# A change to a kernel

A Trainium2 kernel in raw Bass. Each change is traced through the code before it is run; then its result is given, and at the end why.

## The inputs

From the reference program:

~~~python
D_MODEL = 1024
BATCH = 1
SEQ = 512
DEPTH = 2
DEC_BATCH = 8
DEC_SEQ = 4
PAST_LEN = 2048
PAGE_SIZE = 128
N_MIXERS = 2
N_ATTN_LAYERS = (DEPTH + 1) // 2
N_CONV_LAYERS = DEPTH // 2
HEAD_DIM = 64
N_HEADS = D_MODEL // HEAD_DIM
N_KV_HEADS = 4
GQA_GROUP = N_HEADS // N_KV_HEADS
WINDOW = 128
BLOCK = WINDOW
WIN_BUF = min(WINDOW, PAST_LEN)
CONV_WIDTH = 31
D_CONV = D_MODEL
N_GROUPS = 4
EXPERTS_PER_GROUP = 8
N_EXPERTS = N_GROUPS * EXPERTS_PER_GROUP
TOP_K_IN_GROUP = 2
D_EXPERT = D_MODEL // 4
EPS = 1e-6
NEG_INF = -1e30
kernel_name = 'hybrid_swa_sink_conformer_hmoe_step'
_drawn_inputs = setup_inputs
def setup_inputs(seed: int = 0) -> dict:
    key = jax.random.key(seed)
    ks = jax.random.split(key, 32)
    f32 = jnp.float32
    def nrm(k, shape, scale):
        return jax.random.normal(k, shape, f32) * scale
    qkv_out = (N_HEADS + 2 * N_KV_HEADS) * HEAD_DIM
    return {
        'x_prompt': nrm(ks[0], (BATCH, SEQ, D_MODEL), 1.0),
        'x_sample': nrm(ks[1], (DEC_BATCH, DEC_SEQ, D_MODEL), 1.0),
        'cache_k': nrm(ks[2], (N_ATTN_LAYERS, DEC_BATCH, WIN_BUF, N_KV_HEADS, HEAD_DIM), 1.0),
        'cache_v': nrm(ks[3], (N_ATTN_LAYERS, DEC_BATCH, WIN_BUF, N_KV_HEADS, HEAD_DIM), 1.0),
        'state_conv': nrm(ks[4], (N_CONV_LAYERS, DEC_BATCH, CONV_WIDTH - 1, D_CONV), 1.0),
        'w_qkv': nrm(ks[5], (N_ATTN_LAYERS, D_MODEL, qkv_out), D_MODEL ** -0.5),
        'w_o': nrm(ks[6], (N_ATTN_LAYERS, N_HEADS * HEAD_DIM, D_MODEL), (N_HEADS * HEAD_DIM) ** -0.5),
        'attn_sinks': nrm(ks[7], (N_ATTN_LAYERS, N_HEADS), 0.5),
        'w_pw1': nrm(ks[8], (N_CONV_LAYERS, D_MODEL, 2 * D_CONV), D_MODEL ** -0.5),
        'b_pw1': nrm(ks[9], (N_CONV_LAYERS, 2 * D_CONV), 0.02),
        'w_dw': nrm(ks[10], (N_CONV_LAYERS, CONV_WIDTH, D_CONV), CONV_WIDTH ** -0.5),
        'b_dw': nrm(ks[11], (N_CONV_LAYERS, D_CONV), 0.02),
        'conv_ln_g': 1.0 + nrm(ks[12], (N_CONV_LAYERS, D_CONV), 0.02),
        'conv_ln_b': nrm(ks[13], (N_CONV_LAYERS, D_CONV), 0.02),
        'w_pw2': nrm(ks[14], (N_CONV_LAYERS, D_CONV, D_MODEL), D_CONV ** -0.5),
        'b_pw2': nrm(ks[15], (N_CONV_LAYERS, D_MODEL), 0.02),
        'norm_mix_g': 1.0 + nrm(ks[16], (DEPTH, D_MODEL), 0.02),
        'norm_ffn_g': 1.0 + nrm(ks[17], (DEPTH, D_MODEL), 0.02),
        'w_group_router': nrm(ks[18], (DEPTH, D_MODEL, N_GROUPS), D_MODEL ** -0.5),
        'b_group_router': nrm(ks[19], (DEPTH, N_GROUPS), 0.01),
        'w_expert_router': nrm(ks[20], (DEPTH, D_MODEL, N_EXPERTS), D_MODEL ** -0.5),
        'b_expert_router': nrm(ks[21], (DEPTH, N_EXPERTS), 0.01),
        'w_gate': nrm(ks[22], (DEPTH, N_EXPERTS, D_MODEL, D_EXPERT), D_MODEL ** -0.5),
        'w_up': nrm(ks[23], (DEPTH, N_EXPERTS, D_MODEL, D_EXPERT), D_MODEL ** -0.5),
        'w_down': nrm(ks[24], (DEPTH, N_EXPERTS, D_EXPERT, D_MODEL), D_EXPERT ** -0.5),
        'final_norm_g': 1.0 + nrm(ks[25], (D_MODEL,), 0.02),
    }
def setup_inputs(seed=0):
    import zlib
    import numpy as np
    out = dict(_drawn_inputs(seed))
    spreads = {}
    factors = {}
    for name, (base, spread) in spreads.items():
        noise = np.random.default_rng([zlib.crc32(name.encode()), seed]).standard_normal(out[name].shape)
        drawn = base * np.exp(spread * noise) if base else spread * noise
        out[name] = jnp.asarray(drawn.astype(out[name].dtype))
    for name, factor in factors.items():
        out[name] = (out[name] * factor).astype(out[name].dtype)
    return out
~~~

## The kernel

This version passes the check below. Parts that the changes do not touch are left out, as marked.

~~~python
from contextlib import ExitStack
import numpy as np
import concourse.bass as bass
from concourse import mybir
from concourse.alu_op_type import AluOpType as ALU
F32 = mybir.dt.float32
F32R = mybir.dt.float32r
I32 = mybir.dt.int32
U32 = mybir.dt.uint32
ACT = mybir.ActivationFunctionType
AX_X = mybir.AxisListType.X
ds = bass.ds
P = 128
D = 1024
KT = D // P
NP, NB, NQ = 512, 8, 4
NS = NB * NQ
T = NP + NS
TH = T // 2
NT = 5
H, HKV, DH = 16, 4, 64
G4 = H // HKV
WIN = 128
CW = 31
HIST = CW - 1
SEG = HIST + NQ
UW = HIST + NP + NB * SEG
# ... lines 28 to 40 left out
V_MIX, V_FFN, V_BA, V_BG, V_BDW, V_LNG, V_LNB, V_BPW2, V_DW = 0, 2, 4, 5, 6, 7, 8, 9, 10
NV = V_DW + CW
PE_TAPS = 3
ACT_TAPS = 8
END_TAPS = 10
assert ACT_TAPS % 4 == 0
def rows_of(t):
    return P if t < 4 else NS
class Steps:
    def __init__(self, eng, sem, start=0):
        self.eng, self.sem, self.start, self.n = eng, sem, start, 0
# ... lines 52 to 61 left out
def after(eng, sem, n):
    if not (isinstance(n, int) and n <= 0):
        eng.wait_ge(sem, n)
def settle(eng, sem):
    eng.sem_inc(sem, 1)
def hybrid_step(nc, x_prompt, x_sample, cache_k, cache_v, state_conv, w_qkv, w_o, attn_sinks,
# ... lines 68 to 72 left out
    def sb(name, shape, dt=F32):
        return ctx.enter_context(nc.sbuf_tensor(name, shape, dt))
    in_use = []
    def sem(name):
        in_use.append(nc.alloc_semaphore(name))
        return in_use[-1]
# ... lines 79 to 82 left out
    with ctx:
        ps = ctx.enter_context(nc.psum_tensor("ps", [P, 8, 512], F32))
        x_T = sb("x_T", [P, KT, T])
        at = {}
# ... lines 87 to 92 left out
        areaA = sb("areaA", [P, KT * T])
        at["B"] = nc.sbuf_base
        areaB = sb("areaB", [P, KT * UW])
# ... lines 96 to 99 left out
        ident = sb("ident", [P, P])
        ones = sb("ones", [P, P])
        before = sb("before", [P, P])
        slot_no = sb("slot_no", [P, CAP])
        chan = sb("chan", [P, KT, NV])
# ... lines 105 to 115 left out
        def halves(name, shape, area, first=0):
# ... lines 117 to 123 left out
        eps_col = small[:, 0:1]
# ... lines 125 to 130 left out
        NK = WIN + NS
# ... lines 132 to 135 left out
        half = lambda a: a.rearrange("p (c t) -> p c t", c=2)
# ... lines 137 to 146 left out
        def first_columns(sp, name, w, at):
            columns_landed[name] = [nc.alloc_semaphore(f"{name}_weights_landed{s}") for s in range(2)]
            for s in range(2):
                sp.dma_start(wring[:, s], columns(w, at[s])).then_inc(columns_landed[name][s], 16)
# ... lines 151 to 158 left out
        def load_down(sp, l, e, s):
            sp.dma_start(ring_down(s), rows_by_partition(w_down, l, e)).then_inc(down_landed[l][s], 16)
        w_q = w_qkv[0][:, 0:1024].rearrange("(k p) (m a i c) -> m a i p k c", p=P, m=2, a=2, i=G4)
        def attention_stage():
            x_in = areaS[:, :].rearrange("p (t d) -> p t d", t=NT)
            vals = areaA[0:NV, 0:D]
            x_high = halves("mix_x_high", [P, KT, T], "h_T")
            x_low = halves("mix_x_low", [P, KT, T], "C")
            v_halves = halves("v_halves", [P, 2, KT, 256], "ring", 8256)
            o_high = halves("o_high", [P, KT, T], "ring", 13888)
            o_low = halves("o_low", [P, KT, T], "S")
            w = w_halves_A
            junk = scratch[:, 12352:13376]
            sq = areaB[:, 0:2 * T].rearrange("p (b t) -> p b t", b=2)
# ... lines 173 to 186 left out
            s_probs = h_flat[:, NB * NK:2 * NB * NK].rearrange("p (b s) -> p b s", b=NB)
            s_p_T = h_flat[:, 2560:3584].rearrange("p (b r) -> p b r", b=NB)
# ... lines 189 to 199 left out
                                axis=1).astype(np.float32)
            pick_dram = nc.inline_tensor(pick, "head_pick").ap()
# ... lines 202 to 207 stand in the diff
            w_high = [sem(f"mix_w_high{s}") for s in range(2)]
            w_ready = [sem(f"mix_w_ready{s}") for s in range(2)]
# ... lines 210 to 212 left out
            squared, rooted, inverted, diag_ready = sem("mix_squared"), sem("mix_rooted"), sem("mix_inverted"), sem("mix_diag_ready")
# ... lines 214 to 219 left out
            scored, top_step, topped, exped = sem("scored"), sem("top_step"), sem("topped"), sem("exped")
            sunk, sunk_exped, totalled, norm_step, normed = sem("sunk"), sem("sunk_exped"), sem("totalled"), sem("norm_step"), sem("normed")
            inv_step = sem("inv_step")
            probs_turned, probs_kept, mixed = sem("probs_turned"), sem("probs_kept"), sem("mixed")
            o_high_done, o_ready = sem("o_high_done"), sem("o_ready")
            s_scored, s_step, s_shifted, s_exped = sem("sample_scored"), sem("sample_step"), sem("sample_shifted"), sem("sample_exped")
            s_turned, s_new_turned, s_kept, s_new_kept = sem("sample_turned"), sem("sample_new_turned"), sem("sample_kept"), sem("sample_new_kept")
            s_mixed, s_normed = sem("sample_mixed"), sem("sample_normed")
            s_o_turned, s_o_kept, s_o_high, s_o_ready = sem("sample_o_turned"), sem("sample_o_kept"), sem("sample_o_high"), sem("sample_o_ready")
            added = [sem(f"w_o_added{s}") for s in range(2)]
# ... lines 230 to 233 left out
            score_bank = lambda a, n: ps[:, 2 + a, (n % 2) * 256:(n % 2 + 1) * 256]
            turned_bank = lambda n: ps[:, 4 + n % 2, :].rearrange("p (a c q) -> p a c q", a=2, c=2)
# ... lines 236 to 242 stand in the diff
            landed_by = lambda i: 32 * min(i // 2 + 1, 5) + 64 * max(i // 2 - 4, 0)
            def load_weights(sp, i):
# ... lines 245 to 249 left out
                elif i < Q0:
                    src = columns(w_qkv[0], 1024 + i * P)
                    for a in range(2):
                        sp.dma_start(wring[:, s, 4 * a:4 * a + 4], src[:, 4 * a:4 * a + 4]).then_inc(w_landed[s], 16)
# ... lines 254 to 258 left out
            with nc.Block() as block:
                @block.sync
                def _(sp):
                    for t in range(NT):
                        src = x_prompt2[t * P:(t + 1) * P, :] if t < 4 else x_sample2
                        sp.dma_start(x_in[0:rows_of(t), t, :], src).then_inc(x_landed[t], 16)
# ... lines 265 to 276 left out
                    for new, old in ((k_sample, cache_k), (v_sample, cache_v)):
                        sp.dma_start(new[0, :, 0:WIN - NQ].rearrange("b s g d -> b s (g d)"),
                                     old[0, :, NQ:WIN].rearrange("b s g d -> b s (g d)")).then_inc(kv_stored, 16)
# ... lines 280 to 352 left out
                    a.wait()
# ... lines 354 to 363 stand in the diff
                        if t >= 3:
                            pe.wait_ge(x_kept, t - 2)
                        for k in range(KT):
                            mm = pe.transpose(ps[:, b + k // 4, (k % 4) * P:(k % 4) * P + r],
                                              x_in[0:r, t, k * P:(k + 1) * P], ident[0:r, 0:r])
                        mm.then_inc(x_turned, 1)
                    TERMS = ((0, x_high), (0, x_low), (1, x_high))
                    def project(i, bank, ks, cs=(0, 1)):
                        s = i % 2
                        for k in ks:
                            for which, x in TERMS:
                                for c in cs:
                                    mm = pe.matmul(ps[:, bank + c, 0:TH], w[:, s, which, k, :], x[:, k, c * TH:(c + 1) * TH],
                                                   start=(k == 0 and which == 0 and x is x_high), stop=(k == KT - 1 and which == 1))
                        return mm
                    pe.wait_ge(x_ready, 3)
# ... lines 380 to 385 stand in the diff
                    pe.wait_ge(w_ready[1], 1)
                    project(1, 0, range(KT)).then_inc(projected[1], 1)
                    pe.wait_ge(diag_ready, NT)
                    pe.wait_ge(vals_kept, 1)
# ... lines 390 to 428 left out
                    def score(j, hf):
# ... lines 430 to 434 left out
                        for n in (2 * hf, 2 * hf + 1):
                            for a in range(2):
                                lo = DH * a
# ... lines 438 to 440 left out
                    def turn(j, n):
                        pe.wait_ge(normed, 4 * j + n + 1)
                        after(pe, probs_kept, 4 * j + n - 1)
                        for a in range(2):
                            for c in halves_of(n):
                                mm = pe.transpose(turned_bank(n)[:, a, c, :], probs[:, j % 2, n, a, c * P:(c + 1) * P], ident[:, :])
                        mm.then_inc(probs_turned, 1)
                    def mix(j, n):
                        pe.wait_ge(probs_kept, 4 * j + n + 1)
                        if n == 0:
                            after(pe, o_ready, j)
                            if j == 0:
                                pe.wait_ge(sink_ready, 5)
                        for c in halves_of(n):
                            for a in range(2):
                                g = 2 * (j // 4) + a
                                mm = pe.matmul(ps[DH * a:DH * a + DH, 6, n * P:(n + 1) * P], v_rows[:, n - 1 + c, g * DH:(g + 1) * DH],
                                               p_T[:, (4 * j + n) % 3, a, c, :], start=(c == halves_of(n)[0]), stop=(c == 1))
                        mm.then_inc(mixed, 1)
                    def sample_scores():
                        pe.wait_ge(q_kept, 8)
                        pe.wait_ge(k_kept, 2)
                        for b in range(NB):
                            for new in range(2):
                                for g in range(HKV):
                                    lo, m = DH * (g % 2), g // 2
                                    q = s_q_new[lo:lo + DH, b].rearrange("p k t -> p (k t)")
                                    keys = k_T[lo:lo + DH, m, NP:T] if new else s_keys_T[lo:lo + DH, b, m, :]
                                    at = slice(WIN, NK) if new else slice(0, WIN)
# ... lines 470 to 481 stand in the diff
                    def sample_mix():
                        pe.wait_ge(s_kept, 1)
                        pe.wait_ge(s_new_kept, 1)
                        pe.wait_ge(vcache_landed, 16)
                        for new in range(2):
                            for b in range(NB):
                                for g in range(HKV):
                                    out = ps[32 * g:32 * g + 32, 7, b * DH:(b + 1) * DH]
                                    rows = s_pn_T[:, b, 32 * g:32 * g + 32] if new else s_p_T[:, b, 32 * g:32 * g + 32]
                                    vals = v_rows[0:NS, 4, g * DH:(g + 1) * DH] if new else s_val_rows[:, b, g * DH:(g + 1) * DH]
                                    mm = pe.matmul(out, rows, vals, start=(new == 0 and b == 0), stop=(new == 1 and b == NB - 1))
                        mm.then_inc(s_mixed, 1)
# ... lines 494 to 500 stand in the diff
                        nxt = Q0 + j + 1
                        score(j, 0)
                        if j >= 2:
                            mix(j - 2, 3)
# ... lines 505 to 513 left out
                        if j >= 1:
                            mix(j - 1, 0)
                            turn(j - 1, 2)
                        if j < 7:
                            project(nxt, 0, range(4, KT)).then_inc(projected[nxt % 2], 1)
                        if j >= 1:
# ... lines 520 to 558 stand in the diff
                        back(n, 1).then_inc(projected[n % 2], 1)
                    for n in range(2, KT):
                        back(n, 0)
                        back(n, 1).then_inc(projected[n % 2], 1)
# ... lines 563 to 565 left out
                @block.scalar
                def _(act):
# ... lines 568 to 574 stand in the diff
                        nc.scalar.activation(x_T[:, :, t * P:t * P + r],
                                             ps[:, b:b + 2, :].rearrange("p b (k t) -> p (b k) t", t=P)[:, :, 0:r],
                                             ACT.Copy).then_inc(x_kept, 1)
                    def x_highs(t):
                        r = rows_of(t)
                        act.wait_ge(x_gain_done, t + 1)
                        nc.scalar.activation(x_high[:, :, t * P:t * P + r], x_gained[:, t % 2, :, 0:r], ACT.Copy).then_inc(x_high_done, 1)
                    def high(i):
# ... lines 583 to 585 left out
                        nc.scalar.activation(w[:, s, 0], wring[:, s], ACT.Copy).then_inc(w_high[s], 1)
# ... lines 587 to 595 left out
                    nc.scalar.activation(v_halves[:, 0], w_v, ACT.Copy).then_inc(v_high, 1)
# ... lines 597 to 602 left out
                    nc.scalar.activation(rstd_cols, ssq, ACT.Sqrt, scale=1.0 / D, bias=eps_col).then_inc(rooted, 1)
                    act.wait_ge(spread, 1)
                    nc.scalar.activation(rstd_row[:, 0:NP], ps[:, 6, :], ACT.Copy).then_inc(rstd_kept, 1)
                    nc.scalar.activation(rstd_row[:, NP:T], ps[:, 7, 0:NS], ACT.Copy).then_inc(rstd_kept, 1)
                    for t in range(NT):
                        r = rows_of(t)
                        act.wait_ge(v_projected, t + 1)
                        nc.scalar.activation(v_rows[0:r, t, :], ps[0:r, 2 + t % 2, 0:256], ACT.Copy,
                                             scale=rstd_cols[0:r, t:t + 1]).then_inc(v_kept, 1)
# ... lines 612 to 615 left out
                    for r in range(4):
                        act.wait_ge(keys_turned, r + 1)
                        nc.scalar.activation(s_keys_T[:, 2 * r:2 * r + 2].rearrange("p b m s -> p (b m s)"), ps[:, 6 + r % 2, :],
                                             ACT.Copy).then_inc(keys_kept, 1)
                    def exps(j, hf):
                        act.wait_ge(topped, 2 * j + hf + 1)
# ... lines 622 to 629 left out
                    def sink_exps(j):
                        act.wait_ge(sunk, j + 1)
                        nc.scalar.activation(gap[:, j % 2], gap[:, j % 2], ACT.Exp, scale=0.125).then_inc(sunk_exped, 1)
                    def keep(j, n):
# ... lines 634 to 637 left out
                        nc.scalar.activation(p_T[:, i % 3, :, c:2, :], turned_bank(n)[:, :, c:2, :], ACT.Copy).then_inc(probs_kept, 1)
                    def keep_out_high(j):
                        act.wait_ge(mixed, 4 * j + 4)
                        nc.scalar.activation(o_high[:, j, 0:NP], ps[:, 6, :], ACT.Copy).then_inc(o_high_done, 1)
# ... lines 642 to 655 left out
                    for b in range(NB):
                        if b == 0:
                            act.wait_ge(s_shifted, 2)
                        nc.scalar.activation(s_probs[:, b, :], s_probs[:, b, :], ACT.Exp, scale=0.125, bias=s_nbias[:, b:b + 1],
                                             accum_out=s_total[:, b:b + 1]).then_inc(s_exped, 1)
                        if b in (2, 4):
                            keep(7, (b - 2) // 2)
# ... lines 663 to 672 stand in the diff
                        if n + 2 < KT:
                            high(O0 + n + 2)
                        act.wait_ge(added[n % 2], n // 2 + 1)
                        if n >= 2:
                            act.wait_ge(summed, n - 1)
# ... lines 678 to 686 stand in the diff
                        after(v, x_ready, t - 1)
                        v.tensor_tensor(x_gained[:, t % 2, :, 0:r], x_T[:, :, t * P:t * P + r],
                                        chan[:, :, V_MIX:V_MIX + 1].to_broadcast([P, KT, r]), ALU.mult).then_inc(x_gain_done, 1)
                    def x_lows(t):
                        r = rows_of(t)
                        v.wait_ge(x_high_done, t + 1)
                        at = slice(t * P, t * P + r)
# ... lines 694 to 700 left out
                    for t in range(1, NT):
                        gain(t)
                        x_lows(t - 1)
                        if t == 3:
# ... lines 705 to 710 stand in the diff
                    v.reciprocal(rstd_cols, rstd_cols).then_inc(inverted, 1)
                    v.wait_ge(inverted, 1)
                    for t in range(NT):
                        r = rows_of(t)
# ... lines 715 to 723 left out
                    def keep_q(j):
# ... lines 725 to 727 left out
                        v.tensor_tensor(half(q_T[:, j % 2, :]), ps[:, 0:2, 0:TH], half(rstd_row[:, :]), ALU.mult).then_inc(norm_step, 1)
                        v.wait_ge(norm_step, j + 1)
                        v.tensor_copy(s_q_new[:, :, j, :], q_T[:, j % 2, NP:T].rearrange("p (b t) -> p b t", b=NB)).then_inc(q_kept, 1)
                    def tops(j, hf):
# ... lines 732 to 745 left out
                        v.tensor_scalar(nbias[:, j % 2, c], top[:, j % 2, c], -0.125, None, ALU.mult).then_inc(topped, 1)
                    def sink_gap(j):
                        v.tensor_tensor(gap[:, j % 2], sinks[:, j, :], top[:, j % 2], ALU.subtract).then_inc(sunk, 1)
                    def normalise(j):
# ... lines 750 to 753 left out
                        v.reciprocal(inv[:, j % 2], total[:, j % 2]).then_inc(inv_step, 1)
# ... lines 755 to 760 left out
                    def keep_out_low(j):
                        v.wait_ge(o_high_done, j + 1)
                        v.tensor_tensor(o_low[:, j, 0:NP], ps[:, 6, :], o_high[:, j, 0:NP].bitcast(F32), ALU.subtract).then_inc(o_ready, 1)
# ... lines 764 to 774 left out
                    v.tensor_copy(ks_out, ps[0:NS, 7, 256:512]).then_inc(k_kept, 1)
# ... lines 776 to 791 left out
                    for b in range(0, NB, 3):
                        n = min(3, NB - b)
                        rows = ps[:, (0, 1, 7)[b // 3], 0:n * NK].rearrange("p (b s) -> p b s", s=NK)
                        s.done(v.tensor_tensor(s_probs[:, b:b + n, :], rows, s_bias[:, b:b + n, :], ALU.add))
                    s.wait()
                    s.link(v.tensor_reduce(s_top, s_probs, AX_X, ALU.max))
# ... lines 798 to 818 stand in the diff
                        v.tensor_copy(s_o[lo:lo + DH, 4 * m:4 * m + 4, :].rearrange("p i (b t) -> p i b t", t=NQ),
                                      rows.rearrange("p b (i t) -> p i b t", i=G4)).then_inc(s_o_kept, 1)
                    v.wait_ge(s_o_high, 1)
# ... lines 822 to 828 stand in the diff
                        if n == 3:
                            v.wait_ge(route_landed[0], 64)
                            v.tensor_tensor(w_route[:, :, :], w_route[:, :, :], chan[:, :, V_FFN:V_FFN + 1].to_broadcast([P, KT, NR]),
                                            ALU.mult).then_inc(route_scaled[0], 1)
        std, rstd = areaS[:, 0:T], areaS[:, T:2 * T]
        def norm_stage(name, prefetch=None):
            sq = areaS[:, 2 * T:4 * T].rearrange("p (b t) -> p b t", b=2)
            squared, used, rooted = sem(name + "_squared"), sem(name + "_used"), sem(name + "_rooted")
            with nc.Block() as block:
# ... lines 838 to 842 left out
                def _(act):
                    for k in range(KT):
                        if k >= 2:
                            act.wait_ge(used, k - 1)
                        nc.scalar.activation(sq[:, k % 2, :], x_T[:, k, :], ACT.Square).then_inc(squared, 1)
                    act.wait_ge(used, KT)
                    nc.scalar.activation(half(std), ps[:, 0:2, 0:TH], ACT.Sqrt, scale=1.0 / D,
                                         bias=eps_col).then_inc(rooted, 1)
                    act.wait_ge(rooted, 1)
# ... lines 852 to 870 left out
        class Columns:
# ... lines 872 to 878 left out
            def high(self, act, s, n):
                act.wait_ge(self.landed[s], self.step * n + self.step)
                after(act, self.projected[s], n)
                nc.scalar.activation(self.w[:, s, 0], wring[:, s], ACT.Copy).then_inc(self.high_ready[s], 1)
# ... lines 883 to 911 left out
        def project_back_stage(name, w, w_halves, operand, norm, offset, l, rows_stored, stores):
            sq = areaB[:, 0:2 * T].rearrange("p (b t) -> p b t", b=2)
# ... lines 914 to 916 left out
            added = [sem(f"{name}_added{s}") for s in range(2)]
            squared, summed = sem(f"{name}_squared"), sem(f"{name}_summed")
            inverted, scaled, out = sem(f"{name}_inverted"), sem(f"{name}_scaled"), sem(f"{name}_operand_ready")
            route_landed[l], route_scaled[l] = sem(f"route_weights_landed{l}"), sem(f"route_weights_scaled{l}")
            with nc.Block() as block:
# ... lines 922 to 940 left out
                def _(pe):
# ... lines 942 to 948 stand in the diff
                        cols.multiply(pe, s, 0, first=s == 0)
                    def turn(n):
                        for s in range(2):
                            pe.wait_ge(added[s], n)
                            cols.multiply(pe, s, n)
                            sums(2 * n + s - 2, s, isinstance(n, int) and n == 1 and s == 0, False)
# ... lines 955 to 960 left out
                def _(v):
                    if norm:
                        v.reciprocal(ln_std, ln_std).then_inc(inverted, 1)
                    if norm:
                        v.wait_ge(inverted, 1)
                    def scale(k):
                        v.tensor_tensor(operand[:, k, :], operand[:, k, :], ln_std, ALU.mult).then_inc(scaled, 1)
                    cols.x_lows(v, operand, scale if norm else None)
                    def add(n, last):
                        for s in range(2):
# ... lines 971 to 974 left out
                            v.scalar_tensor_tensor(xs, ps[:, 2 * s:2 * s + 2, 0:TH], off, xs,
                                                   ALU.add, ALU.add).then_inc(added[s], 1)
# ... lines 977 to 985 left out
                def _(act):
                    cols.high(act, 0, 0)
                    for k in range(KT):
                        if norm:
                            act.wait_ge(scaled, k + 1)
                            nc.scalar.activation(operand[:, k, :], operand[:, k, :], ACT.Silu,
                                                 scale=chan[:, k, V_LNG:V_LNG + 1], bias=chan[:, k, V_LNB:V_LNB + 1]).then_inc(out, 1)
# ... lines 993 to 995 left out
                    def square(n, first, last):
                        for s in range(2):
                            if not last:
                                cols.high(act, s, n + 1)
                            act.wait_ge(added[s], n + 1)
# ... lines 1001 to 1008 left out
        def conv_stage():
# ... lines 1010 to 1017 left out
            inverted, scaled = sem("mix1_inverted"), sem("mix1_scaled")
# ... lines 1019 to 1231 left out
        def layernorm_stage():
# ... lines 1233 to 1239 left out
            sq = areaS[:, 2048:2048 + 2 * T].rearrange("p (b t) -> p b t", b=2)
            centred, squared, summed = sem("ln_centred"), sem("ln_squared"), sem("ln_summed")
            rooted = sem("ln_rooted")
            with nc.Block() as block:
# ... lines 1244 to 1274 left out
                def _(act):
                    for k in range(KT):
# ... lines 1277 to 1279 left out
                        nc.scalar.activation(sq[:, k % 2, :], c_T[:, k, :], ACT.Square).then_inc(squared, 1)
                    act.wait_ge(summed, KT)
                    nc.scalar.activation(half(ln_std), ps[:, 2:4, 0:TH], ACT.Sqrt, scale=1.0 / D, bias=eps_col).then_inc(rooted, 1)
                    act.wait_ge(rooted, 1)
# ... lines 1284 to 1302 left out
        final_gain, final_gain_landed = areaC[:, 3 * D:4 * D], nc.alloc_semaphore("final_gain_landed")
# ... lines 1304 to 1326 left out
        def table_matmuls(pe, match_ready, j, table_made, bank):
            for c in range(2 * NT):
                pe.wait_ge(match_ready, 2 * NT * j + c + 1)
                for a in range(2):
                    mm = pe.matmul(table(bank)[a * CAP:(a + 1) * CAP, :], match[:, c, :], tagged[c // NT][:, c % NT, :],
# ... lines 1332 to 1338 stand in the diff
            h_out = areaB[:, 2048:2048 + 3 * D].rearrange("p (b n) -> p b n", b=3)
            logits_T = areaB[:, 5120:5120 + T - 256]
            rooted, logits_T_done, logits_T_kept = sem(f"rooted{l}"), sem(f"logits_T_done{l}"), sem(f"logits_T_kept{l}")
            logits_done, turned = sem(f"logits_done{l}"), sem(f"x_turned{l}")
            filled, step, exped = sem(f"route_filled{l}"), sem(f"route_step{l}"), sem(f"route_exped{l}")
            dif_ready, choice_ready, ranked = sem(f"route_dif_ready{l}"), sem(f"choice_ready{l}"), sem(f"ranked{l}")
# ... lines 1345 to 1351 stand in the diff
                @block.sync
# ... lines 1353 to 1372 left out
                def _(pe):
                    pe.wait_ge(route_scaled[l], 1)
                    for k in range(KT):
                        for c in range(2):
# ... lines 1377 to 1391 stand in the diff
                            mm = pe.transpose(ps[0:r, b + k // 4, (k % 4) * P:(k % 4 + 1) * P],
                                              h_T[:, k, t * P:t * P + r], ident[:, :])
                        mm.then_inc(turned, 1)
                    pe.wait_ge(logits_T_kept, 2)
                    for t in range(NT):
                        r, lo, at = rows_of(t), 64 * (t // 2 > 0), (t - 2 * (t // 2 > 0)) * P
# ... lines 1398 to 1404 left out
                    for u in range(NT):
                        mm = pe.matmul(ps[:, 3, (u + 1) * NE:(NT + 1) * NE].rearrange("p (t e) -> p t e", e=NE), ones[:, :],
                                       taken[:, u:u + 1, :].to_broadcast([P, NT - u, NE]), start=False, stop=(u == NT - 1))
                    mm.then_inc(ranked, 1)
# ... lines 1409 to 1415 stand in the diff
                        if t >= 3:
                            act.wait_ge(h_stored[t % 3], 16)
                        by_part = ps[0:r, b:b + 2, :].rearrange("p c n -> p (c n)").rearrange("t (p k) -> t k p", k=KT)
                        nc.scalar.activation(h_out[0:r, t % 3, :].rearrange("t (k p) -> t k p", k=KT), by_part,
                                             ACT.Copy, scale=rstd[0:r, t:t + 1]).then_inc(h_scaled, 1)
# ... lines 1421 to 1427 stand in the diff
                    nc.scalar.activation(g_exp, g_exp, ACT.Exp).then_inc(exped, 1)
# ... lines 1429 to 1431 left out
                def _(v):
# ... lines 1433 to 1435 left out
                    for k in range(KT):
# ... lines 1437 to 1445 stand in the diff
                        r = rows_of(t)
                        s.done(v.scalar_tensor_tensor(logits[0:r, t, :], route_rows(t)[0:r, :], rstd[0:r, t:t + 1], b_rows[0:r, :],
# ... lines 1448 to 1632 left out
                    def turn(x):
                        pe.wait_ge(gathered[x.s], 16 * x.q + 16)
                        after(pe, turned_kept, x.e - 1)
                        turn_rows(pe, x.s, x.odd).then_inc(turned, 1)
# ... lines 1637 to 1834 left out
                        def mix(t):
                            r = rows_of(t)
                            v.wait_ge(first_scaled, t + 1)
                            v.scalar_tensor_tensor(x_rows[0:r, t, :], pairs[0:r, t, 1, :], weight[0:r, NT + t:NT + t + 1],
                                                   x_rows[0:r, t, :], ALU.mult, ALU.add).then_inc(mixed, 1)
# ... lines 1840 to 1949 left out
    for i, shape in enumerate(_OUTS):
# ... lines 1951 to 1954 left out
~~~

## The check

Each version is built for the chip and then run in the instruction-level simulator with its race detector on. The run must end, and the outputs must be finite and agree with the reference within bounds. A version can fail by a data race, a semaphore race, a deadlock, NaN or inf, wrong values, a read of memory that it has not written, or a refusal by the build. The simulator fills memory that was never written with NaN and refuses most reads of bytes that still belong to an earlier tile. The race detector takes semaphore waits and drains, with what follows from them, as order. Queue order serves between TensorE's matmuls and transposes, except in the row-tile case below; on another engine it does not order a compute instruction's write after an earlier compute instruction's read, whatever the distance. It also counts as data races, when nothing orders them, two engines on one PSUM bank and 32-partition quadrant, reads included; two matmuls from different row tiles of one tiling mode into one bank and quadrant; and two Pool instructions in which different Q7 cores both read or both write the same 16 partitions, the cores being counted from each operand's start partition. A wait on an engine's compute instruction covers its earlier compute instructions. Most reads of SBUF or PSUM bytes last written under another tensor's name are refused, padding included.

## Change 1, to the kernel above

~~~diff
--- before.py
+++ after.py
@@ -202,6 +202,7 @@
             row_dram = nc.inline_tensor(row_vals, "row_values").ap()
             x_landed = [sem(f"x_landed{t}") for t in range(NT)]
             vals_landed, const_step, vals_turned, vals_kept = sem("vals_landed"), sem("const_step"), sem("vals_turned"), sem("vals_kept")
+            gain_landed, gain_turned, gain_kept = sem("gain_landed"), sem("gain_turned"), sem("gain_kept")
             x_turned, x_kept, x_gain_done = sem("x_turned"), sem("x_kept"), sem("x_gain_done")
             x_high_done, x_ready = sem("x_high_done"), sem("x_ready")
             w_landed = [sem(f"mix_w_landed{s}") for s in range(2)]
@@ -236,7 +237,7 @@
             keys_from = lambda n: P if n == 0 else 0
             halves_of = lambda n: (1,) if n == 0 else (0, 1)
             col = lambda a, n: 4 * (n // 2) + 2 * a + n % 2
-            out_banks = lambda n: 4 * (n % 2)
+            out_banks = lambda n: slice(2 + n % 2, 5 + n % 2, 2)
             s_scores = lambda b: ps[:, (0, 1, 7)[b // 3], (b % 3) * NK:(b % 3 + 1) * NK]
             Q0, O0, NW = 2, 10, 18
             w_back = w_o[0].rearrange("(m a i c) n -> m a c i n", m=2, a=2, i=G4)
@@ -354,10 +355,10 @@
                 @block.tensor
                 def _(pe):
                     pe.wait_ge(const_step, 9)
-                    pe.wait_ge(vals_landed, 8 * 16)
+                    pe.wait_ge(gain_landed, 16)
                     for k in range(KT):
-                        mm = pe.transpose(ps[:, 7, k * NV:(k + 1) * NV], vals[:, k * P:(k + 1) * P], ident[0:NV, 0:NV])
-                    mm.then_inc(vals_turned, 1)
+                        mm = pe.transpose(ps[:, 7, 2 * k:2 * k + 2], vals[0:2, k * P:(k + 1) * P], ident[0:2, 0:2])
+                    mm.then_inc(gain_turned, 1)
                     for t in range(NT):
                         r, b = rows_of(t), 2 * (t % 3)
                         pe.wait_ge(x_landed[t], 16)
@@ -380,6 +381,11 @@
                     pe.wait_ge(x_kept, 3)
                     pe.wait_ge(w_ready[0], 1)
                     project(0, 4, range(KT), (0,))
+                    pe.wait_ge(vals_landed, 7 * 16)
+                    pe.wait_ge(gain_kept, 1)
+                    for k in range(KT):
+                        mm = pe.transpose(ps[:, 7, k * NV:(k + 1) * NV], vals[:, k * P:(k + 1) * P], ident[0:NV, 0:NV])
+                    mm.then_inc(vals_turned, 1)
                     pe.wait_ge(x_ready, NT)
                     pe.wait_ge(x_kept, NT)
                     project(0, 4, range(KT), (1,)).then_inc(projected[0], 1)
@@ -470,12 +476,13 @@
                                     mm = pe.matmul(s_scores(b)[32 * g:32 * g + 32, at], q, keys, start=True, stop=True)
                         mm.then_inc(s_scored, 1)
                     def sample_turn():
-                        pe.wait_ge(topped, 16)
-                        pe.wait_ge(probs_kept, 32)
+                        pe.wait_ge(s_shifted, 1)
                         for b in range(NB):
                             pe.wait_ge(s_exped, b + 1)
-                            mm = pe.transpose(ps[:, 2 + b // 4, (b % 4) * P:(b % 4 + 1) * P], s_probs[:, b, 0:WIN], ident[:, :])
+                            mm = pe.transpose(ps[:, b // 4, (b % 4) * P:(b % 4 + 1) * P], s_probs[:, b, 0:WIN], ident[:, :])
                         mm.then_inc(s_turned, 1)
+                    def sample_new_turn():
+                        pe.wait_ge(probs_kept, 32)
                         for b in range(NB):
                             mm = pe.transpose(ps[0:NS, 4 + b // 4, (b % 4) * P:(b % 4 + 1) * P], s_probs[:, b, WIN:NK], ident[:, :])
                         mm.then_inc(s_new_turned, 1)
@@ -494,7 +501,7 @@
                     def sample_out_turn():
                         pe.wait_ge(s_normed, 2)
                         for b in range(NB):
-                            mm = pe.transpose(ps[:, 2 + b // 4, (b % 4) * P:(b % 4 + 1) * P],
+                            mm = pe.transpose(ps[:, b // 4, (b % 4) * P:(b % 4 + 1) * P],
                                               o_twice[:, b].rearrange("p a d -> p (a d)"), ident[:, :])
                         mm.then_inc(s_o_turned, 1)
                     for j in range(8):
@@ -520,39 +527,44 @@
                             mix(j - 1, 1)
                             turn(j - 1, 3)
                             mix(j - 1, 2)
-                    mix(6, 3)
-                    turn(7, 0)
-                    turn(7, 1)
-                    mix(7, 0)
-                    turn(7, 2)
-                    mix(7, 1)
-                    turn(7, 3)
-                    mix(7, 2)
-                    mix(7, 3)
                     OUT = ((0, o_high), (0, o_low), (1, o_high))
-                    def back(n, c):
+                    def back(n, c, ks=range(KT)):
                         s = n % 2
-                        if c == 0:
+                        if c == 0 and ks[0] == 0:
                             pe.wait_ge(w_ready[s], (O0 + n) // 2 + 1)
                             after(pe, added[s], n // 2)
-                        for k in range(KT):
-                            if n == 0 and c == 0:
+                        for k in ks:
+                            if n < 2 and c == 0:
                                 pe.wait_ge(o_ready, k + 1)
                             for which, o in OUT:
-                                mm = pe.matmul(ps[:, out_banks(n) + c, 0:TH], w[:, s, which, k, :], o[:, k, c * TH:(c + 1) * TH],
+                                mm = pe.matmul(ps[:, 2 + n % 2 + 2 * c, 0:TH], w[:, s, which, k, :], o[:, k, c * TH:(c + 1) * TH],
                                                start=(k == 0 and which == 0 and o is o_high), stop=(k == KT - 1 and which == 1))
                         return mm
                     def sums(k, first, last):
                         pe.wait_ge(x_squared, k + 1)
                         for c in range(2):
-                            mm = pe.matmul(ps[:, 6 + c, 0:TH], ones[:, :], sq[:, k % 2, c * TH:(c + 1) * TH],
+                            mm = pe.matmul(ps[64 * c:64 * c + 64, 6, 0:(256, T - 256)[c]], ones[:, 0:64], sq[:, k % 2, (0, 256)[c]:(256, T)[c]],
                                            start=first, stop=last)
                         mm.then_inc(summed, 1)
+                    mix(6, 3)
+                    pe.wait_ge(topped, 16)
+                    back(0, 0, range(0, 6))
+                    back(1, 0, range(0, 6))
+                    turn(7, 0)
+                    turn(7, 1)
+                    back(0, 0, (6,))
+                    mix(7, 0)
+                    turn(7, 2)
+                    back(1, 0, (6,))
+                    mix(7, 1)
+                    turn(7, 3)
                     sample_turn()
-                    pe.wait_ge(s_shifted, 1)
-                    back(0, 0)
+                    mix(7, 2)
+                    sample_new_turn()
+                    mix(7, 3)
+                    back(0, 0, (7,))
                     sample_mix()
-                    back(1, 0)
+                    back(1, 0, (7,))
                     sample_out_turn()
                     pe.wait_ge(s_o_ready, 1)
                     for n in range(2):
@@ -568,7 +580,7 @@
                     rows = [(V_MIX, norm_mix_g), (V_FFN, norm_ffn_g), (V_BA, b_pw1.rearrange("l (a n) -> (l a) n", a=2)),
                             (V_BDW, b_dw), (V_LNG, conv_ln_g), (V_LNB, conv_ln_b), (V_BPW2, b_pw2), (V_DW, w_dw[0])]
                     for at, src in rows:
-                        act.dma_start(vals[at:at + src.shape[0], :], src).then_inc(vals_landed, 16)
+                        act.dma_start(vals[at:at + src.shape[0], :], src).then_inc(gain_landed if at == V_MIX else vals_landed, 16)
                     def take(t):
                         r, b = rows_of(t), 2 * (t % 3)
                         act.wait_ge(x_turned, t + 1)
@@ -663,10 +675,10 @@
                     nc.scalar.activation(s_gap, s_gap, ACT.Exp, scale=0.125).then_inc(s_exped, 1)
                     keep(7, 2)
                     keep(7, 3)
+                    act.wait_ge(s_turned, 1)
+                    nc.scalar.activation(s_p_T.rearrange("p b r -> p (b r)"), ps[:, 0:2, :].rearrange("p c n -> p (c n)"),
+                                         ACT.Copy).then_inc(s_kept, 1)
                     keep_out_high(7)
-                    act.wait_ge(s_turned, 1)
-                    nc.scalar.activation(s_p_T.rearrange("p b r -> p (b r)"), ps[:, 2:4, :].rearrange("p c n -> p (c n)"),
-                                         ACT.Copy).then_inc(s_kept, 1)
                     act.wait_ge(s_o_kept, HKV)
                     nc.scalar.activation(o_high[:, :, NP:T], s_o, ACT.Copy).then_inc(s_o_high, 1)
                     for n in range(KT):
@@ -678,9 +690,9 @@
                         nc.scalar.activation(sq[:, n % 2, :], x_T[:, n, :], ACT.Square).then_inc(x_squared, 1)
                 @block.vector
                 def _(v):
-                    v.wait_ge(vals_turned, 1)
-                    v.tensor_copy(chan[:, :, :].rearrange("p k n -> p (k n)"), ps[:, 7, 0:KT * NV]).then_inc(vals_kept, 1)
-                    v.wait_ge(vals_kept, 1)
+                    v.wait_ge(gain_turned, 1)
+                    v.tensor_copy(chan[:, :, 0:2], ps[:, 7, 0:2 * KT].rearrange("p (k n) -> p k n", n=2)).then_inc(gain_kept, 1)
+                    v.wait_ge(gain_kept, 1)
                     def gain(t):
                         r = rows_of(t)
                         v.wait_ge(x_kept, t + 1)
@@ -705,6 +717,8 @@
                             low(0)
                     x_lows(NT - 1)
                     low(1)
+                    v.wait_ge(vals_turned, 1)
+                    v.tensor_copy(chan[:, :, 2:NV], ps[:, 7, 0:KT * NV].rearrange("p (k n) -> p k n", n=NV)[:, :, 2:NV]).then_inc(vals_kept, 1)
                     v.wait_ge(v_high, 1)
                     v.tensor_tensor(v_halves[:, 1], w_v, v_halves[:, 0].bitcast(F32), ALU.subtract).then_inc(v_ready, 1)
                     v.wait_ge(rooted, 1)
@@ -798,21 +812,21 @@
                     s.link(v.tensor_scalar(s_top, s_top, s_sink8, None, ALU.max))
                     v.tensor_scalar(s_nbias, s_top, -0.125, None, ALU.mult).then_inc(s_shifted, 1)
                     v.tensor_scalar(s_gap, s_top, -1.0, s_sink8, ALU.mult, ALU.add).then_inc(s_shifted, 1)
+                    keep_out_low(6)
                     normalise(7)
-                    keep_out_low(6)
                     v.wait_ge(s_exped, NB + 1)
                     s.link(v.tensor_tensor(s_total, s_total, s_gap, ALU.add))
                     s.link(v.reciprocal(s_inv, s_total))
-                    keep_out_low(7)
                     v.wait_ge(s_new_turned, 1)
                     v.tensor_copy(s_pn_T.rearrange("p b r -> p (b r)"),
                                   ps[0:NS, 4:6, :].rearrange("p c n -> p (c n)")).then_inc(s_new_kept, 1)
+                    keep_out_low(7)
                     v.wait_ge(s_mixed, 1)
                     for a in range(2):
                         v.tensor_tensor(o_twice[:, :, a, :], ps[:, 7, :].rearrange("p (b d) -> p b d", d=DH),
                                         s_inv.unsqueeze(2).to_broadcast([P, NB, DH]), ALU.mult).then_inc(s_normed, 1)
                     v.wait_ge(s_o_turned, 1)
-                    spread_out = ps[:, 2:4, :].rearrange("p c (b r) -> p (c b) r", r=P)
+                    spread_out = ps[:, 0:2, :].rearrange("p c (b r) -> p (c b) r", r=P)
                     for g in range(HKV):
                         lo, m = DH * (g % 2), g // 2
                         rows = spread_out[lo:lo + DH, :, 32 * g + 16 * m:32 * g + 16 * m + 16]
@@ -822,7 +836,7 @@
                     v.tensor_tensor(o_low[:, :, NP:T], s_o, o_high[:, :, NP:T].bitcast(F32), ALU.subtract).then_inc(s_o_ready, 1)
                     for n in range(KT):
                         v.wait_ge(projected[n % 2], (O0 + n) // 2 + 1)
-                        v.tensor_tensor(half(x_T[:, n, :]), ps[:, out_banks(n):out_banks(n) + 2, 0:TH], half(x_T[:, n, :]),
+                        v.tensor_tensor(half(x_T[:, n, :]), ps[:, out_banks(n), 0:TH], half(x_T[:, n, :]),
                                         ALU.add).then_inc(added[n % 2], 1)
                         if n + 2 < KT:
                             low(O0 + n + 2)
@@ -942,7 +956,7 @@
                     def sums(k, s, first, last):
                         pe.wait_ge(squared, k + 1)
                         for c in range(2):
-                            mm = pe.matmul(ps[:, 6 + c, 0:TH], ones[:, :], sq[:, s, c * TH:(c + 1) * TH],
+                            mm = pe.matmul(ps[64 * c:64 * c + 64, 6, 0:(256, T - 256)[c]], ones[:, 0:64], sq[:, s, (0, 256)[c]:(256, T)[c]],
                                            start=first, stop=last)
                         mm.then_inc(summed, 1)
                     for s in range(2):
@@ -1332,7 +1346,7 @@
                                    start=(c == 0), stop=(c == 2 * NT - 1))
             mm.then_inc(table_made, 1)
         def route_stage(l):
-            std = areaB[:, 0:T]
+            std = areaB[:, 0:T - 256]
             rstd = small[:, 124:124 + NT]
             std_turned, inverted, gained = sem(f"std_turned{l}"), sem(f"rstd_ready{l}"), sem(f"x_gained{l}")
             h_scaled = sem(f"h_rows_scaled{l}")
@@ -1345,7 +1359,7 @@
             match_ready, table_made = sem(f"match_ready{l}"), sem(f"table_made{l}")
             h_stored = [sem(f"h_rows_stored{l}{b}") for b in range(3)]
             h_banks = (4, 6, 0)
-            std_cols = ps[:, 1, 300:300 + NT]
+            std_cols = lambda t: ps[:, 1, 300 + t:301 + t] if t < 2 else ps[:, 3, 440 + t - 2:441 + t - 2]
             route_rows = lambda t: ps[:, 2, t * NR:(t + 1) * NR] if t < 2 else ps[:, 3, 320 + (t - 2) * NR:320 + (t - 1) * NR]
             rank_cols, count_cols = ps[:, 3, 0:NT * NE], ps[:, 3, NT * NE:(NT + 1) * NE]
             with nc.Block() as block:
@@ -1377,15 +1391,15 @@
                             mm = pe.matmul(ps[64 * c:64 * c + NR, 0, 0:(256, T - 256)[c]], w_route[:, k, :],
                                            x_T[:, k, (0, 256)[c]:(256, T)[c]], start=(k == 0), stop=(k == KT - 1))
                     mm.then_inc(logits_T_done, 1)
-                    pe.wait_ge(rooted, 1)
+                    pe.wait_ge(rooted, 2)
                     for t in range(NT):
-                        r = rows_of(t)
-                        mm = pe.matmul(std_cols[0:r, t:t + 1], std[0:1, t * P:t * P + r], ones[0:1, 0:1], start=True, stop=True)
+                        r, lo, at = rows_of(t), 64 * (t // 2 > 0), (t - 2 * (t // 2 > 0)) * P
+                        mm = pe.matmul(std_cols(t)[0:r, :], std[lo:lo + 1, at:at + r], ones[lo:lo + 1, 0:1], start=True, stop=True)
                     mm.then_inc(std_turned, 1)
                     def turn(t):
                         r, b = rows_of(t), h_banks[t % 3]
                         if t == 2:
-                            pe.wait_ge(inverted, 2)
+                            pe.wait_ge(inverted, 3)
                         if t >= 3:
                             pe.wait_ge(h_scaled, t - 2)
                         for k in range(KT):
@@ -1409,7 +1423,9 @@
                     table_matmuls(pe, match_ready, 0, table_made, 3)
                 @block.scalar
                 def _(act):
-                    nc.scalar.activation(half(std), ps[:, 6:8, 0:TH], ACT.Sqrt, scale=1.0 / D, bias=eps_col).then_inc(rooted, 1)
+                    for lo, n in ((0, 256), (64, T - 256)):
+                        nc.scalar.activation(std[lo:lo + 1, 0:n], ps[lo:lo + 1, 6, 0:n], ACT.Sqrt, scale=1.0 / D,
+                                             bias=eps_col[lo:lo + 1]).then_inc(rooted, 1)
                     def keep(t):
                         r, b = rows_of(t), h_banks[t % 3]
                         act.wait_ge(turned, t + 1)
@@ -1421,7 +1437,7 @@
                     act.wait_ge(logits_T_done, 1)
                     nc.scalar.activation(logits_T[0:NR, 0:256], ps[0:NR, 0, 0:256], ACT.Copy).then_inc(logits_T_kept, 1)
                     nc.scalar.activation(logits_T[64:64 + NR, :], ps[64:64 + NR, 0, 0:T - 256], ACT.Copy).then_inc(logits_T_kept, 1)
-                    act.wait_ge(inverted, 2)
+                    act.wait_ge(inverted, 3)
                     for t in range(4):
                         keep(t)
                     act.wait_ge(dif_ready, 1)
@@ -1437,9 +1453,10 @@
                         v.tensor_scalar(h_T[:, k, :], x_T[:, k, :], chan[:, k, V_FFN + l:V_FFN + l + 1], None,
                                         ALU.mult).then_inc(gained, 1)
                     v.wait_ge(std_turned, 1)
-                    v.reciprocal(rstd[:, 0:4], std_cols[:, 0:4]).then_inc(inverted, 1)
-                    v.reciprocal(rstd[0:NS, 4:5], std_cols[0:NS, 4:5]).then_inc(inverted, 1)
-                    v.wait_ge(inverted, 2)
+                    v.reciprocal(rstd[:, 0:2], ps[:, 1, 300:302]).then_inc(inverted, 1)
+                    v.reciprocal(rstd[:, 2:4], ps[:, 3, 440:442]).then_inc(inverted, 1)
+                    v.reciprocal(rstd[0:NS, 4:5], std_cols(4)[0:NS, :]).then_inc(inverted, 1)
+                    v.wait_ge(inverted, 3)
                     v.wait_ge(logits_done, 1)
                     v.wait_ge(filled, 4)
                     for t in range(NT):
~~~

### Trace

1. Hunks in order.
- New semaphores `gain_landed`, `gain_turned`, `gain_kept`. `out_banks(n)` becomes banks {2,4} or {3,5}.
- PE first transposes only `vals[0:2]` into bank 7, columns 0..15. The full `vals` transpose moves after `project(0, 4, range(KT), (0,))`.
- `sample_turn` and `sample_out_turn` move to banks 0,1. `sample_new_turn` is split off, still on banks 4,5.
- `back` takes `ks`. Its first parts interleave with the row-7 attention steps. `sums` goes to bank 6 only, on partition halves 0..63 and 64..127.
- ACT: one vals DMA now signals `gain_landed`. `s_p_T` is read from banks 0,1, before `keep_out_high(7)`.
- DVE: `chan[:, :, 0:2]` is written early and the rest after `low(1)`. `keep_out_low(6)` and `keep_out_low(7)` move. `spread_out` and the adds use the new banks.
- `project_back_stage` `sums` gets the same bank 6 layout.
- Route stage: `std` has 288 columns on rows 0 and 64. `std_cols(t)` is in bank 1 for t<2 and bank 3, columns 440..442, for t>=2. `inverted` counts 3 and `rooted` counts 2.

2. DMA counts. `rows` has 8 entries, and one (`V_MIX`) goes to `gain_landed`. Seven remain, and PE waits `7 * 16`. `norm_mix_g` has 2 rows, so `vals[0:2]` is covered by 16. These counts agree.

3. Bank 7 early on. DVE reads the gain columns and raises `gain_kept`. PE waits `gain_kept` 1 before rewriting bank 7. DVE reads it again after `vals_turned`, and PE waits `vals_kept` before its later work. The x transposes use banks 0..5. The bank is ordered.

4. SBUF bytes of `vals = areaA[0:NV, 0:D]`, columns 0..1023. Does anything write them before the moved read? `w = w_halves_A` is indexed `w[:, s, which, k, :]`, so 2*2*8*128 = 4096 fp32 columns. `areaA` has 8*544 = 4352. If the name means area A, as it reads, any placement starts at column 0..256 and overlaps `vals`. `high(0)` writes `w[:, 0, 0]`, and `project(0, ...)` requires `w_ready[0]` before the moved transposes. The moved read then finds bytes written under another name. The seven vals DMAs would also be unordered against `high(0)`, since on the printed lines only PE waits `vals_landed`. The definition of `w_halves_A` is left out, so this is strong but not proved.

5. Tail of the attention stage, slots. `back(0,0)` accumulates in bank 2 and `back(1,0)` in bank 3, while `turn(7,n)` uses banks 4,5 and `mix` bank 6. The open groups of `back(0,0)`, `back(1,0)` and `mix` share no bank with one another. Banks 2,3 held scores, and `pe.wait_ge(topped, 16)` precedes. Whether `exps` reads PSUM is left out.

6. Could the tail deadlock? `back(0,0,range(0,6))` needs `o_ready` 6. `back(0,0,(6,))` and `mix(7,0)` need 7, which comes from `keep_out_low(6)`, which needs `o_high_done` 7, which needs `mixed` 28 from `mix(6,3)`. `turn(7,2)` needs `probs_kept` 29, which is `keep(7,0)` at b=2. `turn(7,3)` needs 30, which is `keep(7,1)` at b=4. `sample_turn` comes after both, so the ACT exp loop can finish. `sample_new_turn` waits `probs_kept` 32, from `keep(7,3)`, whose turn was already issued. `s_new_turned` precedes `mix(7,3)`, so DVE reaches `keep_out_low(7)`. No cycle shows; where `keep_out_high(6)` stands is left out.

7. Banks 0,1 for the sample part. DVE reads scores there before `s_shifted`, and PE waits `s_shifted` 1. ACT reads into `s_p_T` and raises `s_kept`. `sample_out_turn` waits `s_normed` 2, which follows `s_mixed`, which follows `s_kept`. `back(0,1)` in bank 4 comes after `s_new_kept`. This is closed.

8. `sums`: 64 columns of `ones`, outputs at partitions 0 and 64, sizes 256 and 288, K=128 for both. The two halves are in different quadrants, so each `start` clears only its own. Sqrt reads partitions 0 and 64, one row each, matching `std[lo:lo+1]`. Legal and matched.

9. The route std matmuls. For t=0,1, lo=0 and the output is in bank 1. For t=2,3,4, lo=64, at=0,128,256, last end 288, output in bank 3. Row tiles differ but so do banks, so no PE-PE collision.

10. Bank 3, who touches it next? DVE after `std_turned` runs `v.reciprocal(rstd[:, 2:4], ps[:, 3, 440:442])` and then the `std_cols(4)` read, raising `inverted` to 2 and 3. PE after the std matmuls only defines `turn(t)`, then executes `pe.wait_ge(logits_T_kept, 2)` and the loop over t that makes the logits rows. `route_rows(t)` for t>=2 is `ps[:, 3, 320 + ...]`, the same bank and quadrants. Before the change the reciprocals read only bank 1, while the logits went to banks 2 and 3.

11. Is there a wait between? `logits_T_kept` comes from ACT, whose copies wait `logits_T_done` and follow its Sqrt. Neither depends on the DVE reciprocals. The only PE wait on `inverted` shown is inside `turn` at t == 2, and no turn call can precede `pe.wait_ge(logits_T_kept, 2)` on the printed lines. DVE first runs eight `h_T` gains, so its reads can well fall late. The logits loop body is partly left out, but the diff raises every shown `inverted` wait to 3 and adds none there. The Trainium skill's PSUM page says any two engines on one bank and quadrant collide even at disjoint columns, and that guarding goes by bank and quadrant. PE writing columns 320 up while DVE reads 440..442 is such a conflict.

12. Column overlap in bank 3: `rank_cols` and `count_cols` cover 6*32 = 192 columns, logits end at 320+3*36 = 428 if NR is 36, and std begins at 440. Values do not overlap; only the order is missing.

13. Weighing. Two places fail: the moved `vals` read in an area the weight halves appear to take (unordered DMA and ACT writes), and the unordered DVE reads of bank 3 against the PE logits. Both contain unordered accesses. The second rests on nearly complete printed lines. The forecast is a data race.

Verdict before the run: it fails with a data race (chance of passing: 10 in 100).

### Result

The version failed with a data race.

~~~text
RaceCondition: Single-core race (core 0)
WRITE(w_halves_A_50) without proper synchronization with prior op WRITE(areaA) that updates vals_landed to 16, but this WRITE only waited on vals_landed >= 0. The prior op is SDMA packets on HWDGE queue of Activation (qActDynamicHW) engines 0,1 (#1 on engine 0).
Prior Instruction I-1985 : ACT DMACopy out=[dt.float32@areaA_set+8704:[[4352, 2], [1, 1024]]] in=[dt.float32@in_norm_ffn_g_set:[[1024, 2], [1, 1024]]] queue=qActDynamicHW mode=Copy oob_is_err=True cce_op=AluOpType.bypass single_packet=False ant_dge_precooked=True  update:S[vals_landed]+=16
Current Instruction I-2003 : ACT Activation wait:S[mix_w_landed0]>=32 out=[dt.float32r@w_halves_A_50_set:[[4096, 128], [1, 1024]]] in=[dt.float32@wring_set:[[2048, 128], [1, 1024]], 0, 1, 0] func=ActivationFunctionType.Copy  update:S[mix_w_high0]++1
~~~

## Trying a fix

Step 4 found it: I-1985 fills `vals` row 2 (8704 = 2 * 4352), and I-2003, the `w[:, 0, 0]` copy, waits only on `mix_w_landed0`. The repair must finish the `vals` reads before that copy. Step 11's missing bank 3 wait is mended too.

~~~diff
--- before.py
+++ after.py
@@ -363,4 +363,10 @@
                         r, b = rows_of(t), 2 * (t % 3)
                         pe.wait_ge(x_landed[t], 16)
+                        if t == 3:
+                            pe.wait_ge(vals_landed, 7 * 16)
+                            pe.wait_ge(gain_kept, 1)
+                            for k in range(KT):
+                                mm = pe.transpose(ps[:, 7, k * NV:(k + 1) * NV], vals[:, k * P:(k + 1) * P], ident[0:NV, 0:NV])
+                            mm.then_inc(vals_turned, 1)
                         if t >= 3:
                             pe.wait_ge(x_kept, t - 2)
@@ -382,9 +388,4 @@
                     pe.wait_ge(w_ready[0], 1)
                     project(0, 4, range(KT), (0,))
-                    pe.wait_ge(vals_landed, 7 * 16)
-                    pe.wait_ge(gain_kept, 1)
-                    for k in range(KT):
-                        mm = pe.transpose(ps[:, 7, k * NV:(k + 1) * NV], vals[:, k * P:(k + 1) * P], ident[0:NV, 0:NV])
-                    mm.then_inc(vals_turned, 1)
                     pe.wait_ge(x_ready, NT)
                     pe.wait_ge(x_kept, NT)
@@ -593,4 +594,6 @@
                         nc.scalar.activation(x_high[:, :, t * P:t * P + r], x_gained[:, t % 2, :, 0:r], ACT.Copy).then_inc(x_high_done, 1)
                     def high(i):
+                        if i == 0:
+                            act.wait_ge(vals_turned, 1)
                         s = i % 2
                         act.wait_ge(w_landed[s], landed_by(i))
@@ -1407,4 +1410,5 @@
                                               h_T[:, k, t * P:t * P + r], ident[:, :])
                         mm.then_inc(turned, 1)
+                    pe.wait_ge(inverted, 3)
                     pe.wait_ge(logits_T_kept, 2)
                     for t in range(NT):
~~~

`high(0)` now waits for `vals_turned`, which follows all the `vals` DMAs and reads. The moved transposes need only DMAs, the constants and `gain_kept`, so they precede any wait on `x_kept` and close no cycle. Three x tiles and the gain still go first. The reciprocals leave bank 3 before the logits enter it. The remaining risk is the reordered attention tail, where left-out lines place the `w_o` halves and `keep_out_high(6)`; a pass is somewhat likelier than not. Chance of passing: 66 in 100.

The patched version passed the check.

The run confirms the patch as a whole; it was not run on a chip. It cures the fault: the `vals` reads end before the copy starts. The other seven DMAs can no longer overlap the transposes of x tiles 3 and 4 or `project(0, 4, range(KT), (0,))`. "The repair must finish" is too strong: separate bytes for `vals` would also serve. The `inverted` wait could stand at t == 2 of the logits loop; no run tested it alone. I-1985 fills rows 2 and 3 of `vals`, as its `[4352, 2]` shows, not row 2 alone.

## Why change 1 failed

The deciding rule is that only the full completion count shows that a DMA's data has landed, as the Trainium skill's DMA page says; here ACT's issue of the `vals` DMA does not order it before ACT's later copy. Before the change, PE waited for all eight DMAs ahead of any transpose, and `take`'s wait on `x_turned` carried that order to ACT, likely ahead of `high(0)` (the calls are left out).

A chip would be harmed: a late DMA can overwrite weight halves. By the code, the moved transposes also read `vals` after the weight copy has overwritten at least part of it (not run).

The trace in hindsight. The forecast of a data race was right, and step 4 decided it. That step rested on the left-out definition of `w_halves_A`; the message now confirms the area, with 4096 columns per partition.

Step 13 leaned more on the bank 3 conflict of steps 10 and 11. The message does not mention it, so no run shows it, and lines 1398 to 1404, in and after the logits loop, are left out, so the printed code does not settle that the wait was missing. The patched version closes it by a wait on `inverted` 3 ahead of the logits rows. Step 6 left the place of `keep_out_high(6)` open; the patched version ran to its end, so the reordered tail does not deadlock there.

To carry over. When a read and its DMA wait are moved later, list every write to the aliased bytes that the old wait also held back, including writes on other engines ordered only through a chain of semaphores. When a result moves to another PSUM bank, check also the accesses of other engines to the same bank and quadrant, reads included, before and after it.
